# A change to a kernel

A Trainium2 kernel in raw Bass. Each change is traced through the code before it is run; then its result is given, and at the end why.

## The inputs

From the reference program:

~~~python
D_MODEL = 1024
BATCH = 1
SEQ = 1024
DEPTH = 1
D_MIX = D_MODEL
D_POOL = D_MIX // 2
POOL_WINDOWS = (2, 4, 8, 16)
N_POOL_GROUPS = len(POOL_WINDOWS)
POOL_GROUP = D_POOL // N_POOL_GROUPS
HEAD_DIM = 64
D_ATTN = D_MIX - D_POOL
N_HEADS = D_ATTN // HEAD_DIM
N_KV_HEADS = 2
GQA_GROUP = N_HEADS // N_KV_HEADS
D_KV = N_KV_HEADS * HEAD_DIM
WINDOW = 128
BLOCK = 128
IN_WIDTHS = (D_POOL, D_POOL, D_ATTN, D_KV, D_KV, D_ATTN)
D_IN = sum(IN_WIDTHS)
EPS = 1e-6
NEG_INF = -1e30
CHUNK = 64
Q_BLOCK = 128
H_FOX = 8
H_CHK = 8
W_FOX = H_FOX * HEAD_DIM
W_CHK = H_CHK * HEAD_DIM
LEFT_CHUNKS = 8
MAX_REL = 128
N_REL = 2 * MAX_REL + 1
N_BRANCH = 2
D_FF = 4 * D_MODEL
NEG = -1e30
N_IN = 3 * W_FOX + H_FOX + 3 * W_CHK + N_BRANCH * D_MODEL
SPLITS = tuple(np.cumsum([W_FOX, W_FOX, W_FOX, H_FOX, W_CHK, W_CHK, W_CHK]).tolist())
_drawn_inputs = setup_inputs
def setup_inputs(seed=0):
    out = dict(first_inputs(seed))
    for name, value in second_inputs(seed + 1).items():
        if name != "x":
            out[name + "_2"] = value
    return out
def setup_inputs(seed=0):
    import zlib
    import numpy as np
    out = dict(_drawn_inputs(seed))
    spreads = {}
    factors = {'attn_sinks': 5.432,
     'norm1_2': 8.0,
     'rel_bias_2': 3.264,
     'norm2_2': 3.597,
     'final_norm_2': 2.673}
    for name, (base, spread) in spreads.items():
        noise = np.random.default_rng([zlib.crc32(name.encode()), seed]).standard_normal(out[name].shape)
        drawn = base * np.exp(spread * noise) if base else spread * noise
        out[name] = __import__('jax').numpy.asarray(drawn.astype(out[name].dtype))
    for name, factor in factors.items():
        out[name] = (out[name] * factor).astype(out[name].dtype)
    return out
~~~

## The kernel

This version passes the check below. Parts that the changes do not touch are left out, as marked.

~~~python
import concourse.bass as bass
from concourse import mybir
from contextlib import ExitStack
F32 = mybir.dt.float32
F32R = mybir.dt.float32r
ALU = mybir.AluOpType
ACT = mybir.ActivationFunctionType
EPS = 1e-6
NEG = -1e30
BIG = 3.0e38
H = 512
ROUNDS = 6
# ... lines 13 to 17 left out
        self.stream, self.value, self.cost, self.emit, self.after = stream, value, cost, emit, after
# ... lines 19 to 22 left out
    def __init__(self, plan, engine, name, urgency, unit=1, slack=0):
        self.engine, self.name, self.urgency, self.unit = engine, name, urgency, unit
# ... lines 25 to 39 left out
class Plan:
# ... lines 41 to 56 left out
        users = {}
# ... lines 58 to 70 left out
    def forward(self, ranked):
        queues = {e: [] for e in ("tensor", "vector", "scalar", "gpsimd", "sync")}
        free = dict.fromkeys(queues, 0.0)
        by = {e: [s for s in self.streams if s.engine == e] for e in queues}
        at = {s.name: 0 for s in self.streams}
# ... lines 76 to 131 left out
class Ring:
    def __init__(self, n):
        self.n, self.next, self.users = n, 0, [[] for _ in range(n)]
    def take(self):
        i = self.next % self.n
        self.next += 1
        old, self.users[i] = self.users[i], []
        return i, old
    def free(self, i, *steps):
        self.users[i] = [s for s in steps if s is not None]
# ... lines 142 to 145 left out
def act(n):
    return 95 + 0.83 * n
# ... lines 148 to 155 left out
def two_block_kernel(nc, xt, w1, wo1, w2, wfa, wba, wbb, wo2, wup, wdn, poolw, vec, alibi, relb,
# ... lines 157 to 166 left out
    with ExitStack() as scope:
# ... lines 168 to 185 left out
        cst = sb(scope, "cst", [128, 256])
# ... lines 187 to 225 left out
        tg = sb(scope, "tg", [128, 2, H])
# ... lines 227 to 229 left out
        def ps(name):
            return scope.enter_context(nc.psum_tensor(name, [128, H], F32))
        S = [ps("S%d" % i) for i in range(2)]
        TB = [ps("T%d" % i) for i in range(2)]
        PV = ps("PV")
        DB = [ps("D%d" % i) for i in range(3)] + S
# ... lines 236 to 238 left out
        pe_norm = Stream(P, "tensor", "pe_norm", 0)
# ... lines 240 to 250 left out
        a_ev = Stream(P, "scalar", "act_evac", 3)
# ... lines 252 to 276 left out
        on_pool = [False]
        def split(src, dst_hi, dst_lo, waits, *loads_after, rows=1):
# ... lines 279 to 281 left out
            hi = a_w(act(1024), lambda e: e.copy(dst_hi, Wr[:, r, :]), ld, waits)
            sub = g_w if on_pool[0] else v_w
            lo = sub(pool2(1024) if on_pool[0] else dve_shared(1024), lambda e: e.tensor_tensor(
                dst_lo, Wr[:, r, :], dst_hi.bitcast(F32), ALU.subtract), hi, waits)
            raw_ring.free(r, hi, lo)
            return hi, lo
        def weights(src, rows=1):
            w, old = w_ring.take()
            hi, lo = split(src, Wh[:, w, :], Wl[:, w, :], old, rows=rows)
            return w, hi, lo
        def mm_group(out_ap, terms, waits, cost):
            n = len(terms)
            last = None
            for i in range(0, n, 4):
                part = terms[i:i + 4]
                def emit(e, part=part, i=i):
                    for j, (st, mv, _) in enumerate(part):
                        m = e.matmul(out_ap, st, mv, start=(i + j == 0), stop=(i + j == n - 1))
                    return m
                need = [s for t in part for s in t[2]]
                last = pe(cost * len(part), emit, waits if i == 0 else None, need)
            return last
        def product(wslot, hi, lo, kcount, koff, mh, ml, ready, n=H):
            d, old = d_ring.take()
# ... lines 306 to 311 left out
            return d, mm_group(DB[d][:, 0:n], terms, old, 227 * n // H)
# ... lines 313 to 326 left out
        def run_jobs(order, evac, keep=()):
            for src, key, halves in order:
                job = kept.pop(key) if key in kept else weights(src)
                if key in keep:
                    kept[key] = job
                for half in halves:
                    d, t = proj(job, half)
                    w_ring.free(job[0], t)
                    for x in later:
                        x[0] -= 1
                    while later and later[0][0] <= 0:
                        later.pop(0)[1]()
                    f = evac(key, half, d, t)
                    if f:
                        later.append(list(f))
        def split_to(hi_ap, lo_ap, src, n, waits, after, pool_lo):
            hi = a_norm(act(n), lambda e: e.copy(hi_ap, src), after, waits)
# ... lines 344 to 346 left out
        c_ld = once("dma_cst", cst[:, :], consts[:, 0:256], 128, urgency=0)
# ... lines 348 to 362 left out
        def square_alone(half, k, src, ready, cs):
            i, old = hb_ring.take()
# ... lines 365 to 367 left out
        def squares(half, k, src, ready, cs=every, add=None):
            part, x, n = acc[:, half, cs], src[:, half, k, cs], cs.stop - cs.start
            if k == 0:
                s = a_sq(act(n), lambda e: e.activation(part, x, ACT.Square), ready, acc_free[half])
            else:
                i, old = hb_ring.take()
                s = a_sq(act(n), lambda e: e.activation(hb[:, i, cs], x, ACT.Square), ready, old)
                s = (add or v_sq)((pool2 if add else dve_shared)(n), lambda e: e.tensor_tensor(
                    part, part, hb[:, i, cs], ALU.add), s, acc_free[half])
                hb_ring.free(i, s)
            acc_free[half] = [s]
        def rstd(half, cs=every, bank=PV, old=None, extra=None, alone=None):
            old = pv_ring.take()[1] if old is None else old
            b0, b1 = cs.start // 128, cs.stop // 128
            ms, rs = ms_t[:, half * 4 + b0:half * 4 + b1], rs_t[:, half * 4 + b0:half * 4 + b1]
            def sums(e, src=acc[:, half, cs], at=0):
                for b in range(b0, b1):
                    m = e.matmul(bank[:, at + b:at + b + 1], src[:, (b - b0) * 128:(b - b0 + 1) * 128], ones[:, 0:1],
                                 start=True, stop=True)
                return m
            a = pe_norm((b1 - b0) * 112 + 350, sums, acc_free[half], old, c_ld)
            b = v_norm(100, lambda e: e.tensor_scalar(ms, bank[:, b0:b1], 1.0 / 1024, EPS, ALU.mult, ALU.add), a)
            if alone:
                x, squared = alone
                a = pe_norm((b1 - b0) * 112 + 350, lambda e: sums(e, x, 4), squared, b)
# ... lines 393 to 400 left out
            f = pe_norm((b1 - b0) * 109, lambda e: spread(e, bank), c)
            if extra:
                f = pe_norm((b1 - b0) * 109, lambda e: spread(e, extra[0]), c, extra[1])
            acc_free[half] = [a]
            return f
        def to_h(half, k, src, gcol, rs, waits):
            i, old = hb_ring.take()
            a = v_norm(dve(H) + 50, lambda e: e.scalar_tensor_tensor(
                hb[:, i, :], src[:, half, k, :], vc[:, gcol + k:gcol + k + 1], PV[:, :], ALU.mult, ALU.mult),
                rs, old, norm_in, loaded)
            hi = a_norm(act(H), lambda e: e.copy(Hh[:, half, k, :], hb[:, i, :]), a, waits)
            lo = v_nlo(dve_shared(H), lambda e: e.tensor_tensor(Hl[:, half, k, :], hb[:, i, :],
                                                          Hh[:, half, k, :].bitcast(F32), ALU.subtract), hi, waits)
# ... lines 414 to 421 left out
        for half in range(2):
# ... lines 423 to 431 left out
        for half in range(2):
# ... lines 433 to 443 left out
            rsb_ready[half] = a_norm(act(H), lambda e, half=half: e.copy(rsb[:, half, :], PV[:, :]), rs)
# ... lines 445 to 448 left out
        def scaled(half, d, t):
            return v_ev(dve(H), lambda e: e.tensor_tensor(DB[d][:, :], DB[d][:, :], rsb[:, half, :], ALU.mult), t,
# ... lines 451 to 453 left out
        def q_evac(QQ, half, d, t, waits):
            cs, bank = cols(half), DB[d]
            h0 = a_ev(act(H), lambda e: e.activation(QQ(0)[0:64, cs], bank[0:64, :], ACT.Copy, scale=0.125), t, waits)
            h1 = a_ev(act(H), lambda e: e.activation(QQ(1)[64:128, cs], bank[64:128, :], ACT.Copy, scale=0.125), t)
# ... lines 458 to 463 left out
        def k_evac(K, kset, half, d, t, waits):
            cs, bank = cols(half), DB[d]
            r = [slice(0, 64), slice(64, 128)]
            for h in range(2):
                hi = a_ev(act(H), lambda e, h=h: e.copy(K[r[h], h, 0, cs], bank[r[h], :]), t, waits)
            ends = [hi]
            for h in range(2):
                lo = v_ev(dve(H), lambda e, h=h: e.tensor_tensor(
                    K[r[h], h, 1, cs], bank[r[h], :], K[r[h], h, 0, cs].bitcast(F32), ALU.subtract), hi)
                ends.append(lo)
                ends.append(dma(d_k[kset][half][h], K[r[1 - h], h, :, cs].bitcast(F32), K[r[h], h, :, cs].bitcast(F32),
                                256, lo, waits))
            d_ring.free(d, lo)
            return ends
        def v_copy(d, t, scale=None):
            if scale is not None:
                a = v_ev(dve(H), lambda e: e.tensor_tensor(vt[:, :], DB[d][:, :], rsb[:, scale, :], ALU.mult), t,
                         rsb_ready[scale], vt_free[0])
            else:
                a = a_ev(act(H), lambda e: e.copy(vt[:, :], DB[d][:, :]), t, vt_free[0])
            d_ring.free(d, a)
            return a
        def v_evac(V, half, ready, waits):
            d, old = d_ring.take()
            def tr(e):
                for b in range(4):
                    m = e.transpose(DB[d][:, b * 128:b * 128 + 128], vt[:, b * 128:b * 128 + 128], ident)
                return m
            t = pe(4 * 109, tr, ready, old)
            vt_free[0] = t
            src = DB[d][:, :].rearrange("p (b h c) -> p b h c", b=4, h=2)
            dst = V[:, :, half * 4:half * 4 + 4, :].rearrange("p h b c -> p b h c")
            hi = a_ev(act(H), lambda e: e.copy(dst[:, :, :, 0:64], src), t, waits)
            lo = v_ev(dve(H), lambda e: e.tensor_tensor(dst[:, :, :, 64:128], src,
                                                        dst[:, :, :, 0:64].bitcast(F32), ALU.subtract), hi, waits)
# ... lines 499 to 508 left out
        def swa_front(qt, b):
# ... lines 510 to 512 left out
            si, sold = s_ring.take()
            pi, pold = spr.take()
# ... lines 515 to 546 left out
        def swa_back(row):
# ... lines 548 to 550 left out
            ti, told = t_ring.take()
            xi, xold = ptr.take()
            lo_col = kbs[0] * 256
            def tr(e):
                for kb in kbs:
                    for hh in range(2):
                        m = e.transpose(TB[ti][:, kb * 256 + hh * 128:kb * 256 + hh * 128 + 128],
                                        SPs[:, pi, hh, kb * 128:kb * 128 + 128], ident)
                return m
            t = pe_tr(109 * 2 * len(kbs), tr, nr, told)
# ... lines 561 to 563 left out
            hi = a_pt(act(n), lambda e: e.copy(ph[:, lo_col:H], TB[ti][:, lo_col:H]), t, xold, norm1_end)
# ... lines 565 to 567 left out
            _, pvold = pv_ring.take()
            def pv(e):
                todo = [(kb, p) for kb in kbs for p in (ph, pl)]
                for i, (kb, p) in enumerate(todo):
                    m = e.matmul(PV[:, 0:256], Vs[:, g, b - 1 + kb, :], p[:, kb * 256:kb * 256 + 256],
# ... lines 573 to 576 left out
            for hh in range(2):
                ct = C[hh * 64:hh * 64 + 64, half, 4 + qt, (b % 4) * 128:(b % 4) * 128 + 128]
                c = a_o(act(128), lambda e, hh=hh, ct=ct: e.copy(ct, PV[64:128, hh * 128:hh * 128 + 128]), p, norm1_end)
            for hh in range(2):
                ct = C[hh * 64:hh * 64 + 64, half, 4 + qt, (b % 4) * 128:(b % 4) * 128 + 128]
                o = v_o(dve(128), lambda e, hh=hh, ct=ct: e.tensor_tensor(
                    ct, PV[0:64, hh * 128:hh * 128 + 128], ct, ALU.add), c)
# ... lines 584 to 590 left out
        tg_ring = Ring(2)
        def silu2(d, t):
            i, old = tg_ring.take()
            a = a_ev(act(H), lambda e: e.activation(tg[:, i, :], DB[d][:, :], ACT.Tanh, scale=0.5), t, old)
            s = v_ev(dve(H), lambda e: e.scalar_tensor_tensor(tg[:, i, :], tg[:, i, :], 1.0, DB[d][:, :],
# ... lines 596 to 602 left out
        def ev1(key, half, d, t):
# ... lines 604 to 616 left out
            elif kind == "ag":
                s, st = silu2(d, t)
                ct = C[:, half, 4 + i, :]
                f = v_ev(dve_shared(H), lambda e: e.scalar_tensor_tensor(ct, ct, 0.5, tg[:, s, :], ALU.mult, ALU.mult),
                         st, o_done[i, half])
                tg_ring.free(s, f)
                c_done[half, 4 + i] = f
            elif kind == "u":
# ... lines 625 to 631 left out
                cp = v_ev(dve(H), lambda e: e.tensor_tensor(into, DB[d][:, :], rsb[:, half, :], ALU.mult), t,
# ... lines 633 to 644 left out
                waits = [last, pb_free[half], attn1_end[-1]]
                if half == 0:
                    m = v_ev(90, lambda e: e.tensor_tensor(pt[:, 0:16], src[:, 16:32], rcp[:, g, :], ALU.mult), waits, rc_ld)
# ... lines 648 to 650 left out
                else:
                    f = v_ev(dve_shared(H), lambda e: e.scalar_tensor_tensor(
                        pt, src[:, 16:528], 1.0 / w, uu[:, 16:528], ALU.mult, ALU.subtract), waits)
# ... lines 654 to 658 left out
        def pool_mix(g, half, s, st):
                m, old = d_ring.take()
                mx = pe(858, lambda e: e.matmul(DB[m][:, :], pwt[:, g * 128:g * 128 + 128], pb[:, half, :],
                                                start=True, stop=True), pooled[g, half], old, pw)
                pb_free[half] = mx
                f = v_ev(dve(H), lambda e: e.scalar_tensor_tensor(
                    C[:, half, g, :], DB[m][:, :], sm[:, 8 + g:9 + g], tg[:, s, :], ALU.mult, ALU.mult),
                    mx, st, hsc, norm1_end)
                d_ring.free(m, f)
                tg_ring.free(s, f)
# ... lines 669 to 672 left out
        both = [0, 1]
# ... lines 674 to 676 left out
        def together(half, *jobs):
            banks_ = [d_ring.take() for _ in jobs]
            for k in range(0, 8, 2):
                for (wh, wl, hi, lo, key), (d, old) in zip(jobs, banks_):
                    for n, (W, X, wr) in enumerate(((wh, Hh, hi), (wh, Hl, hi), (wl, Hh, lo))):
                        def emit(e, k=k, n=n, W=W, X=X, d=d):
                            for j in (k, k + 1):
                                m = e.matmul(DB[d][:, :], W[:, j * 128:j * 128 + 128], X[:, half, j, :],
# ... lines 685 to 688 left out
            for (wh, wl, hi, lo, key), (d, old) in zip(jobs, banks_):
                f = ev1(key, half, d, t)
                if f:
                    later.append(list(f))
# ... lines 693 to 695 left out
        for (n, key), (wh, wl) in zip(first, places):
            resident.append((wh, wl, *split(w1[n], wh, wl, None), key))
# ... lines 698 to 700 left out
        on_pool[0] = True
# ... lines 702 to 720 left out
        run_jobs(J([(10, ("q", 2), both)]), ev1)
        attention1(2)
        run_jobs(J([(11, ("q", 3), both)]), ev1)
        attention1(3)
        run_jobs(J([(14 + i, ("ag", i), both) for i in range(3)]), ev1)
# ... lines 726 to 728 left out
        on_pool[0] = False
        pool_jobs = []
        for g in range(4):
            pool_jobs += [(4 + g, ("pg", g), both), (g, ("u", g), both)]
        run_jobs(J(pool_jobs + [(17, ("ag", 3), both)]), ev1)
# ... lines 734 to 736 left out
        for half in range(2):
# ... lines 738 to 741 left out
        for half in range(2):
# ... lines 743 to 747 left out
        def ev2(n, half, d, t):
            cp = a_ev(act(H), lambda e: e.copy(y[:, half, n, :], DB[d][:, :]), t, h_ready[half][n], h_ready[half][7], h_ready[half][k_order[4]])
# ... lines 750 to 752 left out
        def residual_and_norm(half):
            rs = rstd(half)
            xs = []
            for k in range(8):
                yk, xk = y[:, half, k, :], xb[:, half, k, :]
                a = v_norm(dve(H) + 50, lambda e, k=k, yk=yk: e.scalar_tensor_tensor(
                    yk, yk, vc[:, G_POST + k:G_POST + k + 1], PV[:, :], ALU.mult, ALU.mult), rs, y_ready[half, k])
                b = v_res(dve_shared(H), lambda e, yk=yk, xk=xk: e.tensor_tensor(xk, xk, yk, ALU.add), a, xb_ld[half, k // 2])
                xs.append(b)
# ... lines 762 to 770 left out
        for half in range(2):
            on_pool[0] = False
            run_jobs([(wo1[n], n, [half]) for n in range(8)], ev2)
            if half == 0:
                x1_spill0, _, y0_end = residual_and_norm(0)
        x1_spill1, norm2_end, y_end = residual_and_norm(1)
# ... lines 777 to 783 stand in the diff
        def forget_weights():
            r, rold = raw_ring.take()
            w, wold = w_ring.take()
            ld = dma(d_w[r], Wr[:, r, 0:64], wfa, 32, rold)
            src = Wr[:, r, 0:64].rearrange("p (k c) -> p k c", k=8)
            dst = Wh[:, w, 0:128].rearrange("p (k c) -> p k c", k=8)
            hi = a_w(act(64), lambda e: e.copy(dst[:, :, 0:8], src), ld, wold)
            lo = v_w(dve(64), lambda e: e.tensor_tensor(dst[:, :, 8:16], src, dst[:, :, 0:8].bitcast(F32),
                                                        ALU.subtract), hi)
            raw_ring.free(r, hi, lo)
            return w, dst, lo
        def forget_proj(job, half):
            w, Wf, ready = job
            d, old = d_ring.take()
            terms = [(Wf[:, k, :], Hh[:, half, k, :], h_ready[half][k][0:1] + [ready]) for k in range(8)]
            terms += [(Wf[:, k, :], Hl[:, half, k, :], h_ready[half][k]) for k in range(8)]
# ... lines 800 to 817 stand in the diff
            v = v_res(80, lambda e: e.tensor_tensor(z, fat[:, :, 0:8], fat[:, :, 8:16], ALU.add), cp)
            v = v_res(80, lambda e: e.tensor_tensor(z, z, vc[:, FB:FB + 8].unsqueeze(1).broadcast_to([128, 8, 8]),
                                                   ALU.add), v)
            v = v_res(80, lambda e: e.tensor_scalar(m_, z, 0.0, None, ALU.min), v)
            v = v_res(80, lambda e: e.scalar_tensor_tensor(a_, z, 0.0, m_, ALU.max, ALU.subtract), v)
            a = a_sq(300, lambda e: e.activation(a_, a_, ACT.Exp, scale=-1.0), v)
            v = v_res(80, lambda e: e.tensor_scalar(a_, a_, 1.0, None, ALU.add), a)
            a = a_sq(1600, lambda e: e.activation(a_, a_, ACT.Ln), v)
            v = v_res(80, lambda e: e.tensor_tensor(LL[:, :, :], m_.rearrange("p b h -> p h b"),
                                                   a_.rearrange("p b h -> p h b"), ALU.subtract), a)
            L2 = LL[:, :, :].rearrange("p h b -> p (h b)")
            def cum(e):
                e.matmul(PV[:, 0:64], triu[:, :], L2, start=True, stop=True)
                return e.matmul(PV[:, 64:128], ones, L2, start=True, stop=True)
            t = pe_norm(900, cum, v, cp, tri_ld)
            a = a_sq(act(64), lambda e: e.copy(LL[:, :, :], PV[:, 64:128].rearrange("p (h b) -> p h b", h=8)), t)
            for b in range(1, 7):
                v = v_res(80, lambda e, b=b: e.tensor_tensor(LL[:, :, b], LL[:, :, b - 1], LL[:, :, b], ALU.add), a if b == 1 else v)
            c0 = v_res(100, lambda e: e.tensor_copy(cq[:, :, 0:1], PV[:, 0:64].rearrange("p (h b) -> p h b", h=8)[:, :, 0:1]), v)
            c1 = v_res(100, lambda e: e.tensor_tensor(cq[:, :, 1:8], PV[:, 0:64].rearrange("p (h b) -> p h b", h=8)[:, :, 1:8],
                                                     LL[:, :, 0:7], ALU.add), v)
            t = pe_norm(109, lambda e: e.transpose(PV[0:64, 128:256], cq[:, :, :].rearrange("p h b -> p (h b)"), ident), c1)
            a = a_sq(act(128), lambda e: e.activation(triu[0:64, :], PV[0:64, 128:256], ACT.Copy, scale=-1.0), t)
            pv_ring.free(0, a)
            s = dma(d_s[2], cd, triu[0:64, :], 32, a)
            return c1, s
        slot = []
        for par in range(2):
            slot.append({"QQ": T["QQ%d" % par], "K": T["K%d" % par], "V": T["V%d" % par]})
# ... lines 847 to 849 left out
        cstate = {}
        pair_end = {}
        o_spill = {}
        def head_bias(hd):
            s = hd % 2
            if hd < 8:
                ld = dma(d_nb[s], nb[:, s, :],
                         bass.AP(cd.tensor, hd * 1024, [[0, 128], [1, 1024]]), 512, nb_free[s], cstate["spill"])
# ... lines 858 to 865 left out
        def row_front(hd, qb, bias):
            par, hh = (hd // 2) % 2, hd % 2
            sl = slot[par]
# ... lines 869 to 871 left out
            pi, pold = spr2.take()
# ... lines 873 to 876 left out
            if fox:
                ci = (hd * 8 + qb)
                cap = cq[:, :, :].rearrange("p h b -> p (h b)")[:, ci:ci + 1]
                bb = g_b(pool(nk), lambda e: e.tensor_scalar(buf, nb[:, s, 0:nk], 1.0, cap, ALU.mult, ALU.add),
                         bias, pold, cstate["cq"], x_end)
# ... lines 882 to 896 left out
            for ci_, (a0, a1) in enumerate(chunks):
                si, sold = s_ring.take()
# ... lines 899 to 917 left out
        def pair_back(hd, j, rows):
            par, hh = (hd // 2) % 2, hd % 2
            sl = slot[par]
            q0, q1 = 2 * j, 2 * j + 1
            blocks = []
            for kb in range(rows[0]["k0"], q1 + 1):
                qs = [q for q, r in ((0, rows[0]), (1, rows[1])) if r["k0"] <= kb <= 2 * j + q]
                blocks.append((kb, qs))
            full = [b for b in blocks if len(b[1]) == 2]
            part = [b for b in blocks if len(b[1]) == 1]
            groups, cur, used = [], [], 0
            for b in full + part:
                if used + len(b[1]) > 4:
                    groups.append(cur)
                    cur, used = [], 0
                cur.append(b)
                used += len(b[1])
            groups.append(cur)
            _, pvold = pv_ring.take()
            n_mm = 2 * len(blocks)
            done = 0
            for gi, grp in enumerate(groups):
                ti, told = t_ring.take()
                xi, xold = ptr2.take()
                lay, off = [], 0
                for kb, qs in grp:
                    lay.append((kb, qs, off))
                    off += 128 * len(qs)
                def tr(e, lay=lay, ti=ti):
                    for kb, qs, o in lay:
                        for i, q in enumerate(qs):
                            r = rows[q]
                            c0 = (kb - r["k0"]) * 128
                            m = e.transpose(TB[ti][:, o + i * 128:o + i * 128 + 128],
                                            SP[:, r["pi"], c0:c0 + 128], ident)
                    return m
                t = pe_tr(109 * (off // 128), tr, rows[0]["nr"], rows[1]["nr"], told)
                ph, pl = PTb[:, xi, 0, 0:off], PTb[:, xi, 1, 0:off]
                hi = a_pt(act(off), lambda e, ph=ph, ti=ti, off=off: e.copy(ph, TB[ti][:, 0:off]), t, xold, x_end)
# ... lines 957 to 959 left out
                def pv(e, lay=lay, ph=ph, pl=pl, done=done):
                    i = done
                    for kb, qs, o in lay:
                        for p in (ph, pl):
                            m = e.matmul(PV[:, qs[0] * 128:qs[-1] * 128 + 128], sl["V"][:, hh, kb, :],
# ... lines 965 to 973 left out
            oi, oold = os_ring.take()
            c = a_o(act(256), lambda e: e.copy(osb[0:64, oi, :], PV[64:128, 0:256]), pp, oold, x_end)
            o = v_o(dve(256), lambda e: e.tensor_tensor(osb[0:64, oi, :], PV[0:64, 0:256], osb[0:64, oi, :], ALU.add), c)
# ... lines 977 to 989 left out
        def ev3(key, half, d, t):
# ... lines 991 to 1002 left out
            else:
                c = v_copy(d, t)
                def later():
                    st2["v", pr, half] = v_evac(sl["V"], half, c, old)
                return 1, later
# ... lines 1008 to 1031 stand in the diff
                a = a_ev(act(H), lambda e: e.activation(dst, DB[d][:, :], ACT.Tanh, scale=0.5), t, old)
                d_ring.free(d, a)
                if waits is None:
                    w = dma(d_g[s], gd[i, :, cols(half)], dst, 256, a)
                    tg_ring.free(s, w)
                    gate_end[i, half] = w
                    gate_spill[s] = w
                else:
                    gate_end[i, half] = a
            run_jobs([(w2[24 + i], i, both) for i in ids], ev)
# ... lines 1042 to 1049 stand in the diff
            n_spilled += windows[pr]
            if pr < 6:
                run_jobs(w2jobs(pr + 2, both), ev3)
        pass6, pass7 = pair_end[6], pair_end[7]
        oh, ol = T["oh"], T["ol"]
        o_ready = {}
        def load_o(which, src, waits):
            for i in range(4):
                o_ready[which, i] = split(src[i], oh[:, i, :], ol[:, i, :], waits, list(o_spill[which, i].values()))
# ... lines 1059 to 1070 left out
        def raw_job(src, n):
            r, old = raw4.take()
# ... lines 1073 to 1075 left out
        def operand(src, kn, *ready):
            i, old = wq.take()
            wh, wl = wslot(Wh, i, kn), wslot(Wl, i, kn)
            hi = a_w(act(128 * kn), lambda e: e.copy(wh, src), ready, old)
            lo = v_w(dve_shared(128 * kn), lambda e: e.tensor_tensor(wl, src, wh.bitcast(F32), ALU.subtract), hi, old)
            return i, hi, lo
# ... lines 1082 to 1088 stand in the diff
            (r0, l0), (r1, l1) = jobs
            A11, A12 = cut(r0)
            A21, A22 = cut(r1)
            sx = [x[:, 0:128 * kn].rearrange("p (j f) -> p j f", j=kn) for x in sx_bufs]
            source, used0, used1 = {}, [], []
            cost = pool2(128 * kn)
            if 5 in which:
                s1 = g_s(cost, lambda e: e.tensor_tensor(sx[0], A21, A22, ALU.add), l1, sx_users[0])
                s2 = g_s(cost, lambda e: e.tensor_tensor(sx[1], sx[0], A11, ALU.subtract), s1, l0, sx_users[1])
                source[6], source[5] = (sx[1], s2), (sx[0], s1)
                used1.append(s1)
            if 7 in which:
                s3 = g_s(cost, lambda e: e.tensor_tensor(sx[2], A11, A21, ALU.subtract), l0, l1, sx_users[2])
                source.update({1: (A11, l0), 2: (A12, l0), 4: (A22, l1), 7: (sx[2], s3)})
                used0.append(s3)
                used1.append(s3)
            if 5 in which:
                s4 = g_s(cost, lambda e: e.tensor_tensor(sx[3], A12, sx[1], ALU.subtract), s2, l0, sx_users[3])
                source[3] = (sx[3], s4)
# ... lines 1108 to 1114 stand in the diff
            source, size, mine, raws = {}, {}, {}, []
            for jobs, cut, kn, which, act_slots in classes:
                found, used = weight_sums(jobs, cut, kn, which)
                source.update(found)
                raws += used
# ... lines 1120 to 1126 stand in the diff
                kn, name = size[p], mine[p]
                w, hi, lo = operand(src, kn, ready)
                lows[p] = lo
                sh, sl = slots[name]
                bank = spare if bk == 3 else banks[set_n][bk]
                first = bk not in begun
                begun.add(bk)
# ... lines 1134 to 1138 left out
                for i in range(0, len(terms), 4):
                    part = terms[i:i + 4]
                    def emit(e, part=part, i=i, n=len(terms), bank=bank, first=first):
                        for j, (st, mv, _) in enumerate(part):
# ... lines 1143 to 1145 left out
                    t = pe(227 * len(part), emit, (t_ring.users[1] if bk == 3 else gate[bk]) if i == 0 else None,
                           [s for x in part for s in x[2]])
                wq.free(w, t)
                slot_last[name] = [t]
                f = evac(p, bank, t)
                if bk == 3:
                    t_ring.users[1] = [f]
                else:
                    gate[bk] = [f]
# ... lines 1155 to 1174 left out
        def load_gate(i, *waits):
            ld = dma(d_gl[i % 4], gate_place(i)(i % 8, slice(0, 1024)), gd[i], 512, gate_end[i, 0], gate_end[i, 1],
                     waits, gate_end.get(i - 4))
# ... lines 1178 to 1188 left out
        for k in range(4):
            ld = dma(d_o4[k], o_raw[:, k, :], oad[k], 512, att_end, list(o_spill[0, k].values()))
            hi = a_t(act(1024), lambda e, k=k: e.copy(oh[:, k, :], o_raw[:, k, :]), ld, pass6)
            lo = v_t(dve_shared(1024), lambda e, k=k: e.tensor_tensor(
                ol[:, k, :], o_raw[:, k, :], oh[:, k, :].bitcast(F32), ALU.subtract), hi, pass6)
            o_split.append([hi, lo])
        for name, k0 in (("B11", 0), ("B21", 2), ("B22", 2)):
            slot_ready[name] = o_split[k0:k0 + 2]
        for name, (half, j) in place.items():
# ... lines 1198 to 1202 left out
        for k in range(2):
            x = {(t, j): o_raw[:, k + 2 * j, cols(t)] for t in both for j in both}
# ... lines 1205 to 1210 left out
            for name in ("T2", "T3", "T1", "T4"):
                src, (sh, sl) = x[place[name]], slots[name]
                hi = a_t(act(H), lambda e, sh=sh, src=src, k=k: e.copy(sh[:, k, :], src), made[name], att_end)
# ... lines 1214 to 1218 left out
        banks = [[DB[0], DB[1], DB[2]], [S[0], S[1], TB[0]]]
# ... lines 1220 to 1223 left out
        part_old = [list(tg_ring.users[0]), list(vt_free), list(tg_ring.users[1])]
        def branch_evac(n0):
            p1, u2, u3 = tg[:, 0, :], vt[:, :], tg[:, 1, :]
            s = {}
            def plus(dst, b, *after):
                return v_ev(dve(H), lambda e: e.tensor_tensor(dst, b, p1, ALU.add), after)
# ... lines 1230 to 1235 left out
            def evac(p, bank, t):
                b = bank[:, :]
                if p == 1:
                    s["p1"] = a_ev(act(H), lambda e: e.copy(p1, b), t, part_old[0])
                    return s["p1"]
                if p == 2:
                    return gate_times(0, n0, b, t, False)
                if p == 6:
                    s["u2"] = plus(u2, b, t, s["p1"], part_old[1])
                    return s["u2"]
                if p == 7:
                    s["u3"] = plus(u3, b, t, s["p1"], part_old[2])
                    return s["u3"]
                if p == 4:
                    c = plus(p1, b, t, s["u2"], s["u3"])
                    part_old[0] = [gate_times(0, n0 + 1, p1, c)]
# ... lines 1252 to 1254 left out
                part_old[i] = [gate_times(1, n0 + 1 if p == 5 else n0, dst, c)]
                return c
            return evac
# ... lines 1258 to 1261 left out
        for n2 in range(4):
            group([([raw_job(wba[n2][:, i * H:i * H + H], H) for i in range(2)], half_cut, 2, (1, 2, 3, 4, 5, 6, 7), up_slots)],
                  branch_evac(2 * n2))
        t = pe.steps[-1]
        tg_ring.users[:] = part_old[0], part_old[2]
# ... lines 1267 to 1271 left out
        t_ring.users[0] = bank_old[1][2]
# ... lines 1273 to 1277 left out
        def branch_b(n2):
            job = weights(wbb[n2])
            for half in both:
                for n in (2 * n2, 2 * n2 + 1):
# ... lines 1282 to 1284 left out
                    a = v_ev(dve(H), lambda e, d=d, gv=gv: e.scalar_tensor_tensor(
                        gv, gv, 1.0, DB[d][:, :], ALU.add, ALU.mult), t, gate_end[8 + n, half])
# ... lines 1287 to 1297 left out
        gates(range(12, 13), att_end)
        load_o(1, obd, branch_a_end)
        for i in range(8, n_spilled):
            load_gate(i, branch_a_end, o_ready[1, 3][0])
        gates(range(13, 14), att_end)
        branch_b(0)
        gates(range(14, 15), att_end)
        branch_b(1)
        gates(range(15, 16), att_end)
# ... lines 1307 to 1309 left out
        for half in both:
# ... lines 1311 to 1314 left out
        for half in range(2):
# ... lines 1316 to 1319 left out
        def ev4(n, half, d, t):
            xk = xe[:, half, n, :]
            f = v_ev(dve(H), lambda e: e.tensor_tensor(xk, DB[d][:, :], xk, ALU.add), t, x2_ld[half, n // 2])
# ... lines 1323 to 1333 left out
        def norm_h(half, gcol, order):
            rs = rstd(half)
            for k in order:
                xk = xe[:, half, k, :]
                a = v_norm(dve(H) + 50, lambda e, xk=xk, k=k: e.scalar_tensor_tensor(
                    xk, xk, vc[:, gcol + k:gcol + k + 1], PV[:, :], ALU.mult, ALU.mult), rs, x2_sp[half, k], loaded)
                hi = a_norm(act(H), lambda e, xk=xk, k=k: e.copy(Hh[:, half, k, :], xk), a, h_users[half])
# ... lines 1341 to 1346 left out
        for half in range(2):
            run_jobs([(wo2[n], n, [half]) for n in range(8)], ev4s)
# ... lines 1349 to 1355 left out
        r_ring.users[:] = tg_ring.users
        fs_spill = {}
        d_fs = [Stream(P, "sync", "dma_fs%d" % i, 0, 16) for i in range(2)]
        def ev_up(f, half, d, t):
            i, old = r_ring.take()
            r = tg[:, i, :]
            a = a_ev(act(H), lambda e: e.activation(r, DB[d][:, :], ACT.Relu), t, old, branch_end)
            v = v_ev(dve(H), lambda e: e.scalar_tensor_tensor(r, DB[d][:, :], 0.0, r, ALU.max, ALU.mult), a)
# ... lines 1364 to 1366 left out
        run_jobs([(wup[f], f, [0]) for f in range(4)], ev_up, (2, 3))
        for name, half, k0 in (("B11", 0, 0), ("B21", 0, 4), ("B12", 1, 0), ("B22", 1, 4)):
# ... lines 1369 to 1374 left out
        for k in range(4):
# ... lines 1376 to 1381 left out
            for name, src, done in (("T1", x[0, 0], t1), ("T3", x[1, 0], t3), ("T2", x[1, 1], t2), ("T4", x[0, 1], t4)):
                sh, sl = slots[name]
                hi = a_tn[name](act(H), lambda e, sh=sh, src=src, k=k: e.copy(sh[:, k, :], src), done, branch_end)
# ... lines 1385 to 1388 left out
        run_jobs([(wup[f], f, [1]) for f in (2, 3, 0, 1)], ev_up)
# ... lines 1390 to 1399 left out
        raw4.users[3] = acc_free[0] + acc_free[1]
        d_w4 = d_w + [Stream(P, "sync", "dma_w3", 2, 16)]
        banks = [[DB[0], DB[1], DB[2]], [S[0], S[1], TB[0]]]
# ... lines 1403 to 1411 left out
        held = {"p1": list(r_ring.users[0]), "u2": list(r_ring.users[1]), "u3": list(vt_free)}
        stage_old = [list(sums_end), list(sums_end)]
        p1b, u2b, u3b = tg[:, 0, :], tg[:, 1, :], vt[:, :]
        def up_evac(g, separate=False):
# ... lines 1416 to 1420 left out
            def evac(p, bank, t):
                b = bank[:, :]
                if p == 1:
                    s["p1"] = a_ev(act(H), lambda e: e.copy(p1b, b), t, held["p1"])
                    return s["p1"]
                if p == 6:
                    s["u2"] = v_ev(dve(H), lambda e: e.tensor_tensor(u2b, b, p1b, ALU.add), t, s["p1"], held["u2"])
# ... lines 1428 to 1431 left out
                if p == 2:
                    r = a_ev(act(H), lambda e: e.activation(one(0), b, ACT.Relu), t, old)
                    f[11] = v_ev(dve(H), lambda e: e.scalar_tensor_tensor(one(0), b, 0.0, one(0), ALU.max, ALU.mult), r)
                    return f[11]
                if p == 7:
                    s["u3"] = v_ev(dve(H), lambda e: e.tensor_tensor(u3b, b, p1b, ALU.add), t, s["p1"], held["u3"])
# ... lines 1438 to 1446 left out
                if p == 4:
                    c = v_ev(dve(H), lambda e: e.tensor_tensor(one(1), b, p1b, ALU.add), t, s["p1"], old)
                    held["p1"] = [s["u2"], s["u3"], c]
                    f[21] = square(1, c)
                    return c
                if separate:
                    s["p3"] = a_ev(act(H), lambda e: e.copy(one(7), b), t, old)
# ... lines 1454 to 1458 left out
            def finish():
# ... lines 1460 to 1466 left out
                for i, (o0, o1, done) in enumerate(((0, 3, [f[11], f[21], f[22]]), (3, 4, [t4]), (4, 7, [t1, t2, t3]))):
# ... lines 1468 to 1470 left out
                    sent.append(sp_prev[q])
                f_spill[g] = sent
                stage_old[g % 2] = sent + [t3]
            return evac, finish
# ... lines 1475 to 1480 left out
        def fill(src, kn, after):
# ... lines 1482 to 1488 left out
            for k in range(0, kn, 2):
                h2, l2 = sh[:, k:k + 2, :], sl[:, k:k + 2, :]
                hi = a_f(act(1024), lambda e, h2=h2, l2=l2: e.copy(h2, l2.bitcast(F32)), ld, old)
# ... lines 1492 to 1497 left out
        for g in range(14):
            evac, finish = up_evac(g, g == 0)
            if g == 8:
                std[0] = fill(fsd[0], 4, [f_spill[7], [fs_spill[0, f] for f in range(4)]])
            group([([raw_job(wup[4 + 2 * g + i], 1024) for i in range(2)], up_cut, 4, everything, up_slots)], evac,
# ... lines 1503 to 1506 left out
        def down(n2, half):
# ... lines 1508 to 1510 left out
            for n in (2 * n2, 2 * n2 + 1):
# ... lines 1512 to 1514 left out
                std_done.append(t)
                xk = xe[:, half, n, :]
                f = v_ev(dve(H), lambda e, d=d, xk=xk: e.tensor_tensor(xk, DB[d][:, :], xk, ALU.add), t, x_add[half, n])
# ... lines 1518 to 1538 left out
        unused.append(std[0])
# ... lines 1540 to 1542 left out
        p1_old = [held["p1"], held["u2"]]
        def down_evac(n0, par, have):
            p1t = tg[:, par, :]
            s = {}
            def add(half, n, b, t):
                xk = xe[:, half, n, :]
                x_add[half, n] = v_ev(dve(H), lambda e: e.tensor_tensor(xk, b, xk, ALU.add), t, x_add[half, n])
                return x_add[half, n]
            def add_p1(half, n):
                xk = xe[:, half, n, :]
                x_add[half, n] = g_t(pool2(H), lambda e: e.tensor_tensor(xk, xk, p1t, ALU.add), s["p1"], x_add[half, n])
                return x_add[half, n]
# ... lines 1555 to 1575 stand in the diff
                return add(1, n0, b, t)
            return evac
        def down_cut(kn):
            def cut(r):
                tiles = raw_buf(r)[:, 0:256 * kn].rearrange("p (j i f) -> p i j f", i=2, f=128)
# ... lines 1581 to 1584 left out
        classes = {5: (6, 5, 3), 1: (1, 2, 7, 4)}
        now = {5: {}, 1: {}}
        def next_chunk(which, at):
            c, kn, p0 = chunks[at]
            sent = [s for g in range(p0, p0 + kn) for s in f_spill[g]]
            for i, p in enumerate(classes[which]):
                late = std_done[min(5 + i, 7)] if at == 0 and which == 1 else None
                name = fill(fd[p - 1, :, p0:p0 + kn, :], kn, [sent, late])
                if p in now[which]:
                    unused.append(now[which][p])
                now[which][p] = name
        for step in range(18):
            at = {}
            for which in (5, 1):
                n, j = divmod(step - lag[which], 4)
                if 0 <= n < 4:
                    at[which] = n
                    if j == 0:
                        next_chunk(which, n)
            if 5 not in at and std[1] is None:
                unused += [now[5][p] for p in classes[5]]
                std[1] = fill(fsd[1], 4, [fs_spill[1, f] for f in range(4)])
            j = step % 4
            parts = []
            for n in sorted(set(at.values()), reverse=True):
                c, kn, _ = chunks[n]
                jobs = [raw_job(wdn[c, 2 * j + i, :, 1024 - 256 * kn:1024], 256 * kn) for i in range(2)]
# ... lines 1612 to 1618 stand in the diff
        hb_ring = Ring(4)
        for i in range(4):
            hb_ring.users[i] = [s for u in sx_users for s in u]
        d_ring = Ring(5)
        for i in range(5):
# ... lines 1624 to 1629 left out
        def store(half, k0, k1, cs, *after, by=None):
            if by:
                stores.append(dma(by, out[half, :, k0:k1, cs], xe[:, half, k0:k1, cs], (cs.stop - cs.start) * (k1 - k0) / 2, after))
                return
            s = d_out[len(stores) % len(d_out)]
            stores.append(dma(s, out[half, :, k0:k1, cs], xe[:, half, k0:k1, cs], (cs.stop - cs.start) * (k1 - k0) / 2,
                              after, stores[-len(d_out):][:1] if len(stores) >= len(d_out) else None))
        def last_finals(cuts, one, other):
# ... lines 1638 to 1647 left out
            rs1 = rstd(1, cuts[1], *other, extra=(PV, pv_ring.take()[1]), alone=alone)
# ... lines 1649 to 1655 left out
            cp = a_q(act(n), lambda e: e.copy(spread, PV[:, cs]), rs1, sums_done[0], rs0)
# ... lines 1657 to 1665 left out
        def final(half):
            acc_free[half] = sums_done[0]
            rs = rstd(half)
            for k in range(8):
                xk = xe[:, half, k, :]
                a = v_fin(dve(H), lambda e, xk=xk, k=k: e.scalar_tensor_tensor(
                    xk, xk, vc[:, G_FIN + k:G_FIN + k + 1], PV[:, :], ALU.mult, ALU.mult), rs)
# ... lines 1673 to 1682 left out
        spare = unused.pop(0)
        sh, sl = (x.rearrange("p (j k) h -> p j (k h)", j=2) for x in slots[spare])
        places = [(Wh[:, i, :], Wl[:, i, :]) for i in (w_ring.next % 2, 1 - w_ring.next % 2)]
        places += [(sh[:, j, :], sl[:, j, :]) for j in range(2)]
        olds = [w_ring.users[w_ring.next % 2], w_ring.users[1 - w_ring.next % 2], slot_last[spare], slot_last[spare]]
# ... lines 1688 to 1692 left out
        for cs in quarters:
            for n in range(8):
                d, old = d_ring.take()
# ... lines 1696 to 1700 left out
                t = mm_group(DB[d][:, 0:H // 2], terms, old, 119)
                xk = xe[:, 1, n, cs]
                f = v_ev(dve(H // 2), lambda e, d=d, xk=xk: e.tensor_tensor(xk, DB[d][:, 0:H // 2], xk, ALU.add),
# ... lines 1704 to 1716 left out
        written = stores + [x1_spill0, x1_spill1, cstate["spill"]] + [s.steps[-1] for s in d_o + d_g + d_sp]
# ... lines 1718 to 1790 left out
~~~

## The check

Each version is built for the chip and then run in the instruction-level simulator with its race detector on. The run must end, and the outputs must be finite and agree with the reference within bounds. A version can fail by a data race, a semaphore race, a deadlock, NaN or inf, wrong values, a read of memory that it has not written, or a refusal by the build. The simulator fills memory that was never written with NaN and refuses most reads of bytes that still belong to an earlier tile.

## Change 1, to the kernel above

~~~diff
--- before.py
+++ after.py
@@ -777,7 +777,7 @@
         k_order[:] = range(8)
         x_end = norm2_end + [x1_spill0, x1_spill1]
         nb, osb, fat, SP, PTb = T["nb"], T["os"], T["fat"], T["SP"], T["PTb"]
-        fT = tg[0:16, :, :].rearrange("p a b -> p (a b)")
+        fT = [tg[32 * half:32 * half + 16, 0, :] for half in both]
         cq, LL, triu = T["cq"], T["LL"], T["triu"]
         tri_ld = once("dma_triu", triu[:, :], consts[:, 320:448], 64, norm2_end)
         f_parts = {}
@@ -800,18 +800,20 @@
             t = mm_group(DB[d][0:16, :], terms, old, 227)
             w_ring.free(w, t)
             h_users[half] = t
-            c = a_ev(act(H), lambda e: e.copy(fT[:, half * H:half * H + H], DB[d][0:16, :]), t)
+            c = a_ev(act(H), lambda e: e.copy(fT[half], DB[d][0:16, :]), t)
             d_ring.free(d, c)
             f_parts[half] = c
         def forget_cumulate():
             _, old = pv_ring.take()
-            def tr(e):
-                for b in range(8):
-                    m = e.transpose(PV[:, b * 16:b * 16 + 16], fT[:, b * 128:b * 128 + 128], cst[0:16, 0:16])
+            def tr(e, half):
+                p = 32 * half
+                for b in range(4):
+                    m = e.transpose(PV[:, (half * 4 + b) * 16:(half * 4 + b) * 16 + 16], fT[half][:, b * 128:b * 128 + 128],
+                                    cst[p:p + 16, p:p + 16])
                 return m
-            t = pe_norm(8 * 109, tr, f_parts[0], f_parts[1], old)
+            t = pe_norm(4 * 109, lambda e: tr(e, 0), f_parts[0], old)
+            t = pe_norm(4 * 109, lambda e: tr(e, 1), f_parts[1], t)
             tg_ring.free(0, t)
-            tg_ring.free(1, t)
             ft = fat[:, :, 0:16]
             z, m_, a_ = fat[:, :, 16:24], fat[:, :, 0:8], fat[:, :, 8:16]
             cp = a_sq(act(128), lambda e: e.copy(ft, PV[:, 0:128].rearrange("p (b c) -> p b c", b=8)), t, norm2_end)
@@ -1008,24 +1010,16 @@
         def w2jobs(pr, halves, kinds="qkv"):
             base = 0 if pr < 4 else 12
             return [(w2[base + {"q": 0, "k": 4, "v": 8}[kd] + pr % 4], (kd, pr), halves) for kd in kinds]
-        run_jobs(w2jobs(0, [0]) + w2jobs(1, [0], "qv"), ev3)
-        forget_proj(forget_weights(), 0)
-        run_jobs(w2jobs(1, [0], "k"), ev3)
-        on_pool[0] = False
-        run_jobs(w2jobs(0, [1]), ev3)
-        forget_proj(forget_weights(), 1)
-        cstate["cq"], cstate["spill"] = forget_cumulate()
-        run_jobs(w2jobs(1, [1]), ev3)
         gate_end = {}
         ma_r, ma_x, gb_r, gb_x = (T[n] for n in ("ma_r", "ma_x", "gb_r", "gb_x"))
         ma = lambda n, cs: ma_x[:, n, cs] if n < 1 else ma_r[:, n - 1, cs]
         gbv = lambda n, cs: gb_r[:, n, cs] if n < 1 else gb_x[:, n - 1, cs]
         def gate_place(i):
             return ma if i < 8 else gbv
-        def gates(ids, waits=None):
+        def gates(ids, waits=None, only=None):
             def ev(i, half, d, t):
                 if waits is None:
-                    s, old = tg_ring.take()
+                    s, old = (only, tg_ring.users[only]) if only else tg_ring.take()
                     dst = tg[:, s, :]
                 else:
                     dst, old = gate_place(i)(i % 8, cols(half)), waits
@@ -1042,8 +1036,17 @@
         d_g = [Stream(P, "sync", "dma_g%d" % i, 0, 16) for i in range(2)]
         d_gl = [Stream(P, "sync", "dma_gl%d" % i, 2, 16) for i in range(4)]
         gate_spill = {}
-        windows = [2, 1, 1, 1, 1, 1, 1, 4]
-        n_spilled = 0
+        run_jobs(w2jobs(0, [0]) + w2jobs(1, [0], "qv"), ev3)
+        forget_proj(forget_weights(), 0)
+        run_jobs(w2jobs(1, [0], "k"), ev3)
+        gates(range(1), only=1)
+        on_pool[0] = False
+        run_jobs(w2jobs(0, [1]), ev3)
+        forget_proj(forget_weights(), 1)
+        cstate["cq"], cstate["spill"] = forget_cumulate()
+        run_jobs(w2jobs(1, [1]), ev3)
+        windows = [2, 1, 1, 1, 1, 1, 1, 3]
+        n_spilled = 1
         for pr in range(8):
             attention2(pr)
             gates(range(n_spilled, n_spilled + windows[pr]))
@@ -1082,7 +1085,9 @@
         def block_of(slot, k):
             return slot[k] if isinstance(slot, list) else slot[:, k, :]
         all_order = ((1, 0), (6, 1), (2, 0), (7, 1), (5, 2), (4, 1), (3, 2))
-        one_class_order = ((5, 2), (6, 1), (3, 2), (1, 0), (7, 1), (2, 0), (4, 1))
+        down_order = ((1, 0), (2, 1), (6, 0), (5, 2), (7, 0), (3, 2), (4, 0))
+        down_last_order = ((1, 0), (2, 1), (7, 0), (4, 2))
+        down_first_order = ((5, 2), (6, 0), (3, 2))
         early_order = ((1, 0), (3, 3), (6, 1), (2, 0), (7, 1), (5, 2), (4, 1))
         group_n = [0]
         def weight_sums(jobs, cut, kn, which):
@@ -1108,7 +1113,7 @@
                 used0 += [s2, s4]
                 sx_users[0], sx_users[1] = [s2], [s4]
             return source, ((r0, used0, (1, 2)), (r1, used1, (4,)))
-        def group(classes, evac, spare=None):
+        def group(classes, evac, spare=None, orders=None):
             set_n = group_n[0] % 2
             group_n[0] += 1
             gate = bank_old[set_n]
@@ -1120,7 +1125,7 @@
                 for p in which:
                     size[p], mine[p] = kn, act_slots[p]
             lows, begun = {}, set()
-            for p, bk in early_order if spare else all_order if len(source) == 7 else one_class_order:
+            for p, bk in orders or (early_order if spare else all_order):
                 if p not in source:
                     continue
                 src, ready = source[p]
@@ -1555,21 +1560,25 @@
             def evac(p, bank, t):
                 b = bank[:, :]
                 if p == 1:
-                    s["p1"] = a_ev(act(H), lambda e: e.copy(p1t, b), t, p1_old[par])
-                    p1_old[par] = [add_p1(1, n0 + 1), add_p1(0, n0 + 1)]
+                    f = [add(0, n0, b, t)]
                     if 6 not in have:
-                        p1_old[par].append(add_p1(1, n0))
-                    return s["p1"]
+                        s["p1"] = a_ev(act(H), lambda e: e.copy(p1t, b), f[0], p1_old[par])
+                        p1_old[par] = [add_p1(1, n0)]
+                        f.append(s["p1"])
+                    return f
+                if p == 2:
+                    return add(0, n0, b, t)
                 if p == 6:
                     f = [add(1, n0, b, t)]
-                    if 1 in have:
-                        p1_old[par].append(add_p1(1, n0))
                     if 7 not in have:
                         f += [add(1, n0 + 1, b, t), add(0, n0 + 1, b, t)]
                     return f
-                if p == 2:
-                    return add(0, n0, b, t)
-                if p in (7, 5):
+                if p == 7:
+                    f = [add(1, n0 + 1, b, t)]
+                    if 6 not in have:
+                        f.append(add(0, n0 + 1, b, t))
+                    return f
+                if p == 5:
                     return add(1, n0 + 1, b, t)
                 if p == 4:
                     return add(0, n0 + 1, b, t)
@@ -1612,7 +1621,8 @@
                 ps = [p for which in at if at[which] == n for p in classes[which]]
                 parts.append((jobs, down_cut(kn), kn, ps, {p: now[which][p] for which in at if at[which] == n
                                                            for p in classes[which]}))
-            group(parts, down_evac(2 * j, step % 2, [p for part in parts for p in part[3]]))
+            group(parts, down_evac(2 * j, step % 2, [p for part in parts for p in part[3]]),
+                  orders=down_order if len(at) == 2 else down_first_order if 5 in at else down_last_order)
         to_whole_jobs()
         for half in range(2):
             acc_free[half] = acc_free[half] + raw4.users[3]
~~~

### Trace

1. The hunks in order.
 - `fT`: one flat 16-partition view over both `tg` slots becomes two views, `tg[0:16, 0, :]` and `tg[32:48, 0, :]`, both in slot 0.
 - `forget_proj` copies to `fT[half]`. `forget_cumulate` splits eight transposes into two `pe_norm` steps and no longer frees slot 1.
 - The job order moves. `gates` gains `only`, and gate 0 runs early through `tg` slot 1. `windows` ends in 3 and `n_spilled` starts at 1.
 - Three `down_*` orders replace `one_class_order`, and `group` takes `orders`.
 - `down_evac` cases 1, 2, 6, 7 and 5 are rewritten, and the down loop passes an order.

2. Is the copy to `fT[half]` legal? It reads `DB[d][0:16, :]`, [16, 512], and writes [16, 512]. For half 1 the output starts at partition 32, a quadrant start, and covers 16 partitions. ScalarE may read PSUM and write SBUF. Half 1 occupies partitions 32 to 47, disjoint from half 0. Legal.

3. Are the transposes right? For half 1, `p = 32`: the input is `tg[32:48, 0, b*128...]` and the identity is `cst[32:48, 32:48]`. The old identity was `cst[0:16, 0:16]`. Full 128-wide transposes use `ident`, whose defining line is left out; if it is the first 128 columns of `cst`, the 32..47 diagonal block is also an identity. Both operands start at partition 32, which the Trainium skill (TensorE) lists as a valid row tile start.
 Output columns: half 0, b = 0 gives 0..15; half 0, b = 3 gives 48..63; half 1, b = 0 gives 64..79; half 1, b = 3 gives 112..127. All 128 columns read by `PV[:, 0:128]` are written, in the old layout.

4. Do the two row tiles collide in PV? The Trainium skill (PSUM) says TensorE writes from different row tiles into one bank and quadrant raise a collision when they overlap. Half 0 is in row tile 0 and half 1 in row tile 32, both writing PV. The second step is `pe_norm(..., f_parts[1], t)` with `t` the first step, so completion is asked for explicitly. The next PV write is `cum`, which waits on `v` and `cp`, and `cp` waits on the second `t`. The waits close it, as far as the printed lines show; how the plan lowers a wait within one stream is left out.

5. Is `tg` slot 0 protected? `tg_ring.free(0, t)` carries the second transpose step, which follows the first. A later gate taking slot 0 waits on it. The first writer of slot 0, the `fT` copy, waits only on its matmul, whose operands come from the second norm, after block 1 has used `tg`. That relation is the same for the new partitions.

6. Is `tg` slot 1 protected? `gates(range(1), only=1)` evaluates `(only, tg_ring.users[only])`, and 1 is truthy.
 - Half 0: `old` is block 1's last user list. Tanh writes `tg[:, 1, :]`, the DMA `w` to `gd[0]` follows, and `tg_ring.free(1, w)` runs.
 - Half 1: `old = [w]`, so the second Tanh waits for the spill.
 - Afterwards `users[1]` is the second `w`. The removed `free(1, t)` would have overwritten that, so its removal is needed.
 The ring's `next` is not advanced, and a later `take()` gets either slot with the correct users. Both DMAs on `d_g[1]` are separated by the Tanh wait, so no two are in flight on it.

7. Are names defined before the early call? `gate_end`, `gate_place`, `gates`, `d_g` and `gate_spill` all stand above the moved block in the new text. `both` is set earlier. Gate 0 needs `Hh` of half 1; `residual_and_norm(1)` has already been planned, and `proj` takes the ready steps. The weight split is on VectorE there (`v_w`), since `on_pool[0]` has been False since before the pool jobs; the `on_pool[0] = False` that follows changes nothing.

8. Gate count: the old sum was 2+6+4 = 12 from 0; the new is 1 + (2+6+3) = 12. At pr 0 the range is 1..2; at pr 7 it is 9..11. `load_gate` to 11 and `gates(range(12, 13))` still join up without a gap.

9. Which values does each bank hold? `first = bk not in begun`, so later products in one bank accumulate on earlier ones. The old order gives the targets: (0,n0) = P1+P2; (1,n0) = P1+P6+P5+P3; (0,n0+1) = P1+P6+P7+P4; (1,n0+1) = P1+P6+P7+P5.

10. Combined step, `down_order`. Bank 0 holds in turn P1, P1+P6, P1+P6+P7, P1+P6+P7+P4. Bank 1 holds P2. Bank 2 holds P5, then P5+P3. The evacuations add P1 and P2 to (0,n0); P1+P6 and P5+P3 to (1,n0); P1+P6+P7 and P5 to (1,n0+1); P1+P6+P7+P4 to (0,n0+1). All four match, with no double addition. The two classes may come from different chunks, but the sums are linear over chunks.

11. First steps, class (6, 5, 3). Bank 2: P5 to (1,n0+1). Bank 0: P6 to (1,n0), (1,n0+1) and (0,n0+1), as 7 is absent. Bank 2: P5+P3 to (1,n0). Correct for those products.

12. Last steps, class (1, 2, 7, 4). P1 goes to (0,n0), and through `p1t` to (1,n0). P2 goes to (0,n0). Bank 0 then holds P1+P7, added to (1,n0+1) and, as 6 is absent, to (0,n0+1). P4 alone in bank 2 goes to (0,n0+1). The totals are P1+P2, P1, P1+P7 and P1+P7+P4. Correct.

13. Can ScalarE and VectorE meet in bank 0? In the last steps the copy to `p1t` reads the bank that the VectorE add reads. It waits on `f[0]`, so they are ordered. `f` returns both, so `gate[0]` holds the next matmul into bank 0 behind both. Case 7 returns both of its adds; case 6 already returned a list, so the nested wait form has an existing user.

14. Is `p1t` reused safely? The copy waits on `p1_old[par]`, and `add_p1(1, n0)` becomes its new user. Combined steps do not write `p1t`, so the `held` lists stay until then. Each residual update waits on the previous `x_add[half, n]`, including the GpSimd one, which reads SBUF only.

15. Do the other `group` calls keep their order? Branch and up groups carry seven products, so `all_order`, or `early_order` with `spare`, is still chosen. No remaining printed use of `one_class_order` is left. Raw weight buffer and `sx` frees go by product number in `lows`; the lines that consume them are left out, but each printed wait points to an earlier planned step, so the reordering adds no visible cycle.

16. Weighing. The riskiest new access is the row-tile-32 transpose into PV beside the row-tile-0 one; the `t` in the second `pe_norm` call closes it. The early gate in `tg` slot 1 is closed by `tg_ring.users[only]` and the free with `w`. The product algebra balances in all three step kinds. The remaining doubt is builder handling of the offset transpose and hidden lines. The forecast is a pass.

Verdict before the run: it passes the check (chance of passing: 80 in 100).

### Result

The version passed the check. It also gave the right result on a Trainium2 chip.

## Why change 1 passed

A near version failed with a data race:

~~~text
PsumBankConflict: PSUM bank conflict (core 0): PE WRITE(PV) and the earlier PE WRITE(PV) both use PSUM bank 4, partitions 0-31, and nothing orders them: the earlier instruction is PE instruction #2020 and engine PE is only synchronized with PE instructions through #2008. PSUM collision: two Tensor Engine matmuls from different row tiles (stationary operands at SBUF partitions 0 and 32, tiling mode 32x128) write the same PSUM bank quadrant (partitions 0-127 and 0-127) without ordering. The PE array runs different row tiles of one tiling mode concurrently; on trn2 this is NRT error 1004 (PSUM_COLLISION) at 4 or more fp32 columns per matmul and silently wrong sums at 1-2 columns.
[cut]
~~~

From that version to this one:

~~~diff
--- before.py
+++ after.py
@@ -806,11 +806,12 @@
         def forget_cumulate():
             _, old = pv_ring.take()
-            def tr(e):
-                for b in range(8):
-                    p = b // 4 * 32
-                    m = e.transpose(PV[:, b * 16:b * 16 + 16], fT[b // 4][:, b % 4 * 128:b % 4 * 128 + 128],
+            def tr(e, half):
+                p = 32 * half
+                for b in range(4):
+                    m = e.transpose(PV[:, (half * 4 + b) * 16:(half * 4 + b) * 16 + 16], fT[half][:, b * 128:b * 128 + 128],
                                     cst[p:p + 16, p:p + 16])
                 return m
-            t = pe_norm(8 * 109, tr, f_parts[0], f_parts[1], old)
+            t = pe_norm(4 * 109, lambda e: tr(e, 0), f_parts[0], old)
+            t = pe_norm(4 * 109, lambda e: tr(e, 1), f_parts[1], t)
             tg_ring.free(0, t)
             ft = fat[:, :, 0:16]
~~~

The easiest place to break was `forget_cumulate`. `fT` now puts half 1 at partitions 32 to 47, so its transposes run in the row tile at 32 while half 0 stays in the row tile at 0, and all eight write the one bank of `PV`. Different columns do not help. The PSUM page and the message state the rule: TensorE writes from different row tiles of one tiling mode into one bank and quadrant must be ordered, because the array runs such row tiles concurrently.

The near version put all eight transposes in one `tr(e)` step, with `p = b // 4 * 32`. Its message names PE writes to `PV` from stationary operands at partitions 0 and 32, mode 32x128, with PE synchronized only through #2008 and the earlier write at #2020. The operands at 0 and 32 make that pair a half-0 transpose and a half-1 one; the message does not say which of the four in each half.

This version splits the step. The line `t = pe_norm(4 * 109, lambda e: tr(e, 1), f_parts[1], t)` makes half 1 wait for half 0's completion. The next write to the bank, `cum`, waits on `cp`, which waits on that `t`.

The other changes balance: gate 0 uses `tg` slot 1 through `tg_ring.users[only]`, the windows still reach 12, and the down products sum to the same targets.

The trace in hindsight. Step 4 decided it: it names the two row tiles in `PV` and the wait on `t` that separates them, which is exactly what the near version lacked. Recounted: 2+6+4 and 1+2+6+3 are both 12; the pr 7 gates are 9 to 11; the bank sums of steps 9 to 12 agree with `down_evac`.

Steps resting on left-out lines include 3 (`ident` as a block of `cst`), 4 (how a wait within one stream is lowered), 9 (how the matmul uses `first`), and 15 (the users of `lows`). The pass settles the transpose result and the ordering of step 4; the chip run gave the right result too. It does not show which engine did the split in step 7.

To carry over. When a change moves part of a TensorE operand to another 32-partition start while the outputs stay in one PSUM bank and quadrant and the tiling mode stays the same, check that a completion wait or an explicit drain separates the transposes of the different row tiles; disjoint columns and queue order are not enough.
